# A change to a kernel

A Trainium2 kernel in raw Bass. Each change is traced through the code before it is run; then its result is given, and at the end why.

## The inputs

From the reference program:

~~~python
D_MODEL = 1024
BATCH = 1
SEQ = 1024
DEPTH = 1
DEC_BATCH = 1
DEC_SEQ = 64
PAST_LEN = 512
CHUNK = 64
Q_BLOCK = 128
N_MEM = 256
EPS = 1e-6
BRANCH_W = D_MODEL // 2
N_BRANCH = 3
SB_HEADS = 8
SB_DIM = BRANCH_W // SB_HEADS
SB_W = SB_HEADS * SB_DIM
GLA_HEADS = 4
GLA_DK = 64
GLA_DV = BRANCH_W // GLA_HEADS
GLA_K = GLA_HEADS * GLA_DK
GLA_V = GLA_HEADS * GLA_DV
GLA_RANK = 16
GLA_TAU = 16.0
MEM_HEADS = 4
MEM_DIM = BRANCH_W // MEM_HEADS
MEM_W = MEM_HEADS * MEM_DIM
SPLITS = (SB_W, SB_W, SB_W, GLA_K, GLA_K, GLA_V, GLA_RANK, GLA_V, MEM_W, N_BRANCH * D_MODEL)
IN_W = SB_W * 3 + GLA_K * 2 + GLA_V * 2 + GLA_RANK + MEM_W + N_BRANCH * D_MODEL
N_GROUPS = 4
EXPERTS_PER_GROUP = 8
N_EXPERTS = N_GROUPS * EXPERTS_PER_GROUP
TOP_K = 2
D_EXPERT = D_MODEL // 2
MOE_BLOCK = 128
kernel_name = 'hybrid_stream_sb_gla_hmoe_step'
~~~

The reference program's inputs, by name, type and shape:

~~~text
x_prompt: float32 [1, 1024, 1024]
x_sample: float32 [1, 64, 1024]
mem_prompt: float32 [1, 256, 1024]
cache_sb_k: float32 [1, 1, 512, 8, 64]
cache_sb_v: float32 [1, 1, 512, 8, 64]
state_gla: float32 [1, 1, 4, 64, 128]
cache_mem_k: float32 [1, 1, 256, 4, 128]
cache_mem_v: float32 [1, 1, 256, 4, 128]
norm_mix: float32 [1, 1024]
w_in: float32 [1, 1024, 6672]
w_gla_a2: float32 [1, 16, 256]
b_gla_a: float32 [1, 256]
gla_norm: float32 [1, 512]
norm_mem: float32 [1, 1024]
w_mem_kv: float32 [1, 1024, 1024]
w_branch: float32 [1, 3, 512, 1024]
w_out: float32 [1, 1024, 1024]
norm_ffn: float32 [1, 1024]
w_coarse: float32 [1, 1024, 4]
b_coarse: float32 [1, 4]
w_fine: float32 [1, 4, 1024, 8]
b_fine: float32 [1, 4, 8]
w_e_gate: float32 [1, 32, 1024, 512]
w_e_up: float32 [1, 32, 1024, 512]
w_e_down: float32 [1, 32, 512, 1024]
norm_final: float32 [1024]
~~~

## The kernel

This version passes the check below. Parts that the changes do not touch are left out, as marked.

~~~python
from contextlib import ExitStack
import concourse.bass as bass
from concourse import mybir
F32 = mybir.dt.float32
F32R = mybir.dt.float32r
BF16 = mybir.dt.bfloat16
I32 = mybir.dt.int32
U32 = mybir.dt.uint32
ACT = mybir.ActivationFunctionType
ALU = mybir.AluOpType
AX = mybir.AxisListType
P = 128
D = 1024
KC = D // P
SEQ, DEC = 1024, 64
T = SEQ + DEC
NT = 9
FULL = SEQ // P
# ... lines 19 to 22 left out
SBH, SBD = 8, 64
BW = 512
C_SQ, C_SK, C_SV = 0, 512, 1024
C_GQ, C_GK, C_GV = 1536, 1792, 2048
C_LR, C_GR, C_MQ, C_GT = 2560, 2576, 3088, 3600
RANK, TAU = 16, 16.0
# ... lines 29 to 33 left out
def rows_of(t):
    return P if t < FULL else DEC
class Stage(ExitStack):
# ... lines 37 to 40 left out
    def semaphore(self, name):
# ... lines 42 to 46 left out
def three_pass(nc, out, parts, opens=True, closes=True):
    for i, (wh, wl, xh, xl) in enumerate(parts):
        nc.tensor.matmul(out, wl, xh, start=(opens and i == 0), stop=False)
        nc.tensor.matmul(out, wh, xl, start=False, stop=False)
        last = nc.tensor.matmul(out, wh, xh, start=False, stop=(closes and i == len(parts) - 1))
    return last
def build(nc, io, stop_after=99):
# ... lines 54 to 57 left out
    w_in_k = w_in.rearrange("(k p) n -> p k n", p=P)
# ... lines 59 to 62 left out
    def at(name, shape, dt, off):
        uid[0] += 1
        return nc.alloc_sbuf_tensor_at(f"{name}_{uid[0]}", shape, dt, offset=BASE + off)
    BASE = 16512
    TW = T * 4
    XH, XL = 0, KC * TW
    OS = 2 * KC * TW
    OG, OM = OS + 4 * TW, OS + 8 * TW
    RING = OS + 12 * TW
    CON = RING + 9 * 4096
    R2 = CON + 4096
    END = 212800
    xhi = at("xhi", [P, KC, T], F32R, XH)
    xlo = at("xlo", [P, KC, T], F32R, XL)
# ... lines 77 to 85 left out
    glrT = at("glrT", [P, T], F32, R2)
    R3 = R2 + TW
    def sems(ctx, prefix, names):
        return [ctx.semaphore(f"{prefix}_{n}") for n in names.split()]
    HW = SBH // 2
    kTh = at("kTh", [P, HW, T], F32R, OG)
    kTl = at("kTl", [P, HW, T], F32R, OG + 4 * TW)
    vn = at("vn", [P, NT, BW], F32, OG + 8 * TW)
    Q0 = OG + 8 * TW + 18432
    qh = [at("qh", [P, T], F32R, Q0 + 2 * TW * i) for i in range(2)]
    ql = [at("ql", [P, T], F32R, Q0 + TW + 2 * TW * i) for i in range(2)]
    qbh = at("qbh", [P, P], F32R, R2 + 49152)
    qbl = at("qbl", [P, P], F32R, CON + 3360)
    assert Q0 + 4 * TW + 1024 <= CON
    whk = at("whk", [P, KC, BW], F32R, Q0)
    kn = at("kn", [P, BW], F32, Q0 + 16384)
    wrk = at("wrk", [P, KC, BW], F32, OS)
    wlk = at("wlk", [P, KC, BW], F32R, OS)
# ... lines 104 to 115 stand in the diff
    wlv = at("wlv", [P, KC, BW], F32R, R2 + 32768)
    ATT0, SUF0 = R2 + 16384, R2 + 32768
    attT = [at("attT", [P, 512], F32, SUF0 + off) for off in (4096, 10240, 12288, 14336)]
    over = at("over", [P, T - DEC], BF16, SUF0 + 8192)
    assert SUF0 + 16384 <= R2 + 49152
    vsh = [at("vsh", [P, 3, BW], F32, Q0 + 2 * TW), at("vsh", [P, 6, BW], F32, OS + TW)]
    cvsh = at("cvsh", [P, 4, P], F32, SUF0 + 6144)
    vcol = at("vcol", [P, HW, NT], F32, CON + 3200)
# ... lines 124 to 130 stand in the diff
    STEPS = [(7,), (6, 0), (3, "d"), (5, 1), (4, 2)]
    NS = len(STEPS)
    DSTEP = STEPS.index((3, "d"))
    steps = [(hp, xs) for hp in range(HW) for xs in STEPS]
    NR = len(steps)
# ... lines 136 to 144 left out
        return 1024 * u + (nblk(xs[0]) * P if x != xs[0] else 0)
    blocks = [[(x, j) for x in xs for j in (range(nblk(x)) if x != "d" else ["cache", "own"])] for _, xs in steps]
    fills = [[b[0:2], b[2:4], b[4:5], b[5:6]] if has_d(t) else [b[i:i + 2] for i in range(0, 8, 2)] for t, b in enumerate(blocks)]
# ... lines 148 to 163 stand in the diff
        tb = own.enter_context(nc.psum_tensor("turned", [P, 1024], F32))
        mix = own.enter_context(nc.psum_tensor("mixed", [P, 1024], F32))
        half = lambda t, i: t[:, 512 * i:512 * i + 512]
        def extent(t, i):
            return (DEC, P) if has_d(t) and i == 3 else (P, 512)
        OBK, PQ = half(mix, 0), half(mix, 1)
# ... lines 170 to 182 stand in the diff
            ctx, "vd", "early_in late_in last_in vcol_in vdiffed lastdiffed cvdiffed vlast vzeroed")
        block = ctx.enter_context(nc.Block())
# ... lines 185 to 191 left out
        bycol = lambda ap: ap.rearrange("p (k t) -> p k t", k=4)
        @block.sync
        def _(sp):
# ... lines 195 to 198 left out
            def weights(dst, c0, sem):
                for c in range(4):
                    sp.dma_start(dst[:, 2 * c:2 * c + 2, :], w_in_k[:, 2 * c:2 * c + 2, c0:c0 + BW]).then_inc(sem[c], 16)
            def column(x):
                row = vout[x * P + P - 1:x * P + P, :] if x < FULL else vouts[DEC - 1:DEC, :]
                sp.wait_ge(vstored, 16 * x + 16) if x < FULL else sp.wait_ge(vlast, 16)
                with nc.allow_non_contiguous_dma(reason="one value row as a column"):
                    sp.dma_start(vcol[:, :, x], row.rearrange("o (h p) -> p (o h)", p=P)).then_inc(vcol_in, 16)
            def cache_load(hp):
                C = slice(hp * P, (hp + 1) * P)
                sp.dma_start(cvsh[:, 1:4, :], cvf[P - 1:4 * P - 1, C].rearrange("(b p) c -> p b c", p=P)).then_inc(cv_in, 16)
                sp.dma_start(cvsh[1:113, 0, :], cvf[0:112, C]).then_inc(cv_in, 16)
                sp.dma_start(cvsh[113:P, 0, :], cvf[112:P - 1, C]).then_inc(cv_in, 16)
            def shift(dst, j0, j1, sem):
                sp.dma_start(dst[1:113, :, :], vn[0:112, j0:j1, :]).then_inc(sem, 16)
                sp.dma_start(dst[113:P, :, :], vn[112:P - 1, j0:j1, :]).then_inc(sem, 16)
                i0 = max(j0, 1)
                sp.dma_start(dst[0:1, i0 - j0:, :], vn[P - 1:P, i0 - 1:j1 - 1, :]).then_inc(sem, 16)
# ... lines 217 to 221 left out
            for t in range(NT):
# ... lines 223 to 225 left out
                if t + 2 == NT:
                    sp.wait_ge(normed, NT)
                    sp.dma_start(wrq[0][:, :, :], w_in_k[:, :, C_SQ:C_SQ + P]).then_inc(wq_in, 16)
                    sp.dma_start(cks[:, :, :], ckd[:, :, 0:P]).then_inc(ck_in, 16)
                    sp.dma_start(cvs[:, :, :], cvd[:, :, 0:P]).then_inc(cv_in, 16)
                if t:
                    column(t - 1)
                sp.wait_ge(kcopied, t + 1)
                sp.dma_start(kout[t * P:t * P + P, :] if t < FULL else kouts[:, :], kn[0:r, :]).then_inc(kstored, 16)
# ... lines 235 to 237 left out
                sp.wait_ge(vcopied, t + 1)
                sp.dma_start(vout[t * P:t * P + P, :] if t < FULL else vouts[:, :],
                             vn[0:r, t, :]).then_inc(vstored if t < FULL else vlast, 16)
            last = vsh[1][:, 5, :]
            sp.dma_start(last[1:49, :], vn[0:48, FULL, :]).then_inc(last_in, 16)
            sp.dma_start(last[49:DEC, :], vn[48:DEC - 1, FULL, :]).then_inc(last_in, 16)
# ... lines 244 to 252 stand in the diff
            for hp in range(HW - 1):
                sp.wait_ge(used, NF * (NS * hp + DSTEP + 1))
                sp.dma_start(cks[:, :, :], ckd[:, :, (hp + 1) * P:(hp + 2) * P]).then_inc(ck_in, 16)
                sp.dma_start(cvs[:, :, :], cvd[:, :, (hp + 1) * P:(hp + 2) * P]).then_inc(cv_in, 16)
                cache_load(hp + 1)
                q_load(hp + 2)
            sp.wait_ge(kstored, 16 * NT)
# ... lines 260 to 266 stand in the diff
            q_load(HW + 1)
        @block.gpsimd
        def _(pool):
# ... lines 270 to 280 left out
            def cache_differ(hp):
                pool.wait_ge(cv_in, 64 * hp + 64)
                nc.gpsimd.tensor_tensor(cvs[:, :, :], cvsh[:, :, :], cvs[:, :, :], ALU.subtract).then_inc(cvdiffed, 1)
            pool.wait_ge(masks, 1)
# ... lines 285 to 289 left out
            last.then_inc(qbuilt, 1)
            pool.wait_ge(kcopied, NT)
            pool.drain()
            nc.gpsimd.memset(vsh[0][0:1, 0, :], 0.0).then_inc(vzeroed, 1)
            pool.wait_ge(vprod, NT)
# ... lines 295 to 303 left out
            nc.gpsimd.tensor_tensor(vn[0:DEC, FULL, :], shifted(FULL)[0:DEC, :], vn[0:DEC, FULL, :],
                                    ALU.subtract).then_inc(lastdiffed, 1)
# ... lines 306 to 308 left out
        def _(pe):
            def turn_x(t):
                r = rows_of(t)
                pe.wait_ge(normed, t + 1)
                for q in range(2):
                    if t:
                        pe.wait_ge(xlow, 2 * t - 1 + q)
                    for k in range(4):
                        kk = 4 * q + k
                        last = nc.tensor.transpose(half(zz[0], q)[:, k * P:k * P + r],
                                                   xn[0:r, kk * P:(kk + 1) * P], ident[0:r, 0:r])
                    last.then_inc(xturned, 1)
            def keep(count):
# ... lines 322 to 334 stand in the diff
                last.then_inc(prod, 1)
            def turn_k(t):
                r = rows_of(t)
                pe.wait_ge(kcopied, t + 1)
                if t:
                    pe.wait_ge(klow, t)
                for hp in range(HW):
                    last = nc.tensor.transpose(OBK[:, hp * P:hp * P + r], kn[0:r, hp * P:(hp + 1) * P], ident[0:r, 0:r])
                last.then_inc(kturned, 1)
            def free_pq(e):
                i = events.index(e)
                if i and events[i - 1] in nth:
                    pe.wait_ge(palow, nth[events[i - 1]] + 1)
                elif i:
                    pe.wait_ge(glrd, events[i - 1][2] + 1)
            def query(b, g, q):
                c0, n = GROUPS[g]
# ... lines 352 to 359 stand in the diff
                pe.wait_ge(ck_in, 16 * hp + 16)
                if hp:
                    free_pq(("c", hp, 0))
                else:
                    pe.wait_ge(vcopied, FULL)
                for b in range(4):
                    last = nc.tensor.transpose(ckbank(hp)[:, b * P:(b + 1) * P], cks[:, b, :], ident[:, :])
                last.then_inc(ckturned, 1)
            def score(t):
# ... lines 369 to 391 left out
                if has_d(t):
                    pe.wait_ge(qbuilt, 1)
                    pe.wait_ge(palow, max(nth["c", hp, 0], nth["q", hp, 2]) + 1)
                    for c in range(2):
                        out = zz[0][:, 512:1024] if c == 0 else zz[1][:, 448:512]
                        for i in range(3):
                            q = (qbl, qbh, qbh)[i][:, :]
                            k = (ckTh, ckTl, ckTh)[i][:, :] if c == 0 else (kTh, kTl, kTh)[i][:, hp, SEQ:T]
# ... lines 400 to 404 left out
            def turn(t, i):
                hp, xs = steps[t]
                f = NF * t + i
                bank = half(tb, i % 2)
# ... lines 409 to 414 stand in the diff
                        for b in range(4):
                            a = key0(t, "d", 0) + b * P
                            last = nc.tensor.transpose(bank[:, b * P:(b + 1) * P], src[:, a:a + P], ident[:, :])
                    elif j == "own":
                        a = key0(t, "d", 0) + PAST
                        last = nc.tensor.transpose(bank[0:DEC, 0:P], src[:, a:a + DEC], ident[:, :])
# ... lines 421 to 426 left out
            def average(t, i):
                hp, xs = steps[t]
                src = attT[i]
# ... lines 430 to 469 left out
            K = lambda t: natural(t, whk, wlk, kwl, half(zz[1], t % 2), kcopied, kprod)
            V = lambda t: natural(t, whv, wlv, vwl, half(tb, t % 2), vcopied, vprod)
            for t in range(NT):
                K(t)
                if t + 1 < NT:
                    turn_x(t + 1)
# ... lines 476 to 482 stand in the diff
                query(0, 0, q)
            pe.wait_ge(masks, 1)
            pe.wait_ge(klow, NT)
            pe.wait_ge(vcopied, NT)
            for t in range(NR + 1):
                hp, i = t // NS, t % NS
                if t < NR:
                    if i < 3:
                        pe.wait_ge(palow, nth["q", hp, (2, 0, 1)[i]] + 1)
# ... lines 492 to 504 left out
        def _(act):
# ... lines 506 to 514 left out
                act.wait_ge(inverted, t + 1)
                nc.scalar.activation(stat[0:r, 2:3], stat[0:r, 1:2], ACT.Sqrt).then_inc(rooted, 1)
            def x_high(t):
# ... lines 518 to 523 stand in the diff
                act.wait_ge(sem[c], 16)
                nc.scalar.activation(dst[:, 2 * c:2 * c + 2, :], src[:, 2 * c:2 * c + 2, :], ACT.Copy).then_inc(done, 1)
            def k_copy(t):
                act.wait_ge(kprod, t + 1)
                if t:
# ... lines 529 to 544 stand in the diff
                if b < HW:
                    if b == 1:
                        act.wait_ge(vdiffed, FULL)
                    last = nc.scalar.activation(qh[b % 2][:, c0:c0 + n], PQ[:, 0:n], ACT.Copy, scale=SBD ** -0.5)
                    if g == 2:
                        if b:
                            act.wait_ge(scored, 2 * (NS * (b - 1) + DSTEP) + 2)
                        for u in range(2):
                            R = slice(64 * u, 64 * u + 64)
# ... lines 554 to 560 stand in the diff
            def rest(t):
                for u in range(2):
                    act.wait_ge(scored, 2 * t + u + 1)
# ... lines 564 to 566 left out
                    nc.scalar.activation(sfx[t % 2][:, o:o + w], zz[u][:, z0:z0 + w], ACT.Sigmoid, scale=-1.0).then_inc(sdone, 1)
            def evacuate(t, i):
# ... lines 569 to 573 left out
                nc.scalar.activation(attT[i][0:r, 0:w], half(tb, i % 2)[0:r, 0:w], ACT.Copy).then_inc(tcopied, 1)
# ... lines 575 to 592 left out
            for t in range(NT):
                k_copy(t)
                if t + 1 < NT:
                    x_high(t + 1)
                if t + 2 < NT:
                    square(t + 2)
# ... lines 599 to 605 stand in the diff
                    q_split(0)
            q_high(0, 0)
            for t in range(NR + 1):
                hp, i = t // NS, t % NS
                before, amid = slots[t]
# ... lines 611 to 613 left out
                else:
                    if t < NR:
# ... lines 616 to 620 left out
                high(amid)
                if t == 0:
                    q_split(1)
# ... lines 624 to 631 stand in the diff
                r = rows_of(t)
                ve.wait_ge(squared, t + 1)
                nc.vector.tensor_scalar(stat[0:r, 1:2], stat[0:r, 0:1], EPS, None, ALU.add)
# ... lines 635 to 639 left out
                nc.vector.scalar_tensor_tensor(out=xn[0:r, :], in0=xt[0:r, :], scalar=stat[0:r, 2:3], in1=gmix[0:r, :],
                                               op0=ALU.mult, op1=ALU.mult).then_inc(normed, 1)
            def x_low(t):
# ... lines 643 to 648 stand in the diff
            def w_low(dst, src, hi, c, high, done):
                ve.wait_ge(high, c + 1)
                nc.vector.tensor_tensor(dst[:, 2 * c:2 * c + 2, :], src[:, 2 * c:2 * c + 2, :],
                                        hi[:, 2 * c:2 * c + 2, :].bitcast(F32), ALU.subtract).then_inc(done, 1)
# ... lines 653 to 659 stand in the diff
                    ve.wait_ge(vstored, 16 * FULL)
                    ve.wait_ge(early_in, 48)
                elif j == 2:
                    ve.wait_ge(late_in, 48)
                nc.vector.tensor_tensor(vn[:, j, :], shifted(j), vn[:, j, :], ALU.subtract).then_inc(vdiffed, 1)
            def k_low(t):
                r = rows_of(t)
                ve.wait_ge(khigh, t + 1)
                nc.vector.tensor_tensor(kTl[:, :, t * P:t * P + r], bycol(OBK)[:, :, 0:r],
# ... lines 669 to 675 stand in the diff
                    ve.wait_ge(pahigh, nth["q", b, g] + 1)
                    last = nc.vector.scalar_tensor_tensor(out=ql[b % 2][:, c0:c0 + n], in0=PQ[:, 0:n], scalar=SBD ** -0.5,
                                                          in1=qh[b % 2][:, c0:c0 + n].bitcast(F32), op0=ALU.mult,
                                                          op1=ALU.subtract)
                    if g == 2:
                        for u in range(2):
                            R = slice(64 * u, 64 * u + 64)
                            last = nc.vector.scalar_tensor_tensor(out=qbl[R, R], in0=PQ[R, SEQ - c0:n], scalar=SBD ** -0.5,
                                                                  in1=qbh[R, R].bitcast(F32), op0=ALU.mult,
                                                                  op1=ALU.subtract)
                    last.then_inc(palow, 1)
            def c_low(hp):
                ve.wait_ge(pahigh, nth["c", hp, 0] + 1)
                nc.vector.tensor_tensor(ckTl[:, :], ckbank(hp), ckTh[:, :].bitcast(F32), ALU.subtract).then_inc(palow, 1)
# ... lines 690 to 721 left out
            nc.vector.tensor_copy(identb[:, :], ident[:, :]).then_inc(masks, 1)
# ... lines 723 to 734 left out
            for t in range(NT):
                if t + 1 < NT:
                    x_low(t + 1)
                if t + 2 < NT:
# ... lines 739 to 746 stand in the diff
                    q_split(0)
            for j in range(4):
# ... lines 749 to 751 left out
            for t in range(NR + 2):
                hp, i = t // NS, t % NS
                if t >= 2:
                    collect(t - 2)
                before, amid = slots[t] if t <= NR else ([], [])
# ... lines 757 to 759 left out
                else:
                    if t < NR:
                        scan(t, 0)
                    low(before)
                if t < NR:
                    scan(t, 1)
                low(amid)
                if t == 0:
# ... lines 768 to 775 stand in the diff
    units = [(b, g) for b, (kind, i) in enumerate(BLOCKS[:-1]) for g in range(1 if kind in ("mk", "mv") else 3)]
    first = {kind: units.index((b, 0)) for b, kind in enumerate(BLOCKS[:-1])}
# ... lines 778 to 784 left out
    assert f + 13824 <= CON
# ... lines 786 to 823 left out
    with ExitStack() as own, Stage(nc) as ctx:
        pj2, qk, ub, ob = [own.enter_context(nc.psum_tensor(n, [P, 1024], F32)) for n in ("gproj", "gpair", "gupd", "gout")]
        QB = [qk[:, 0:512], qk[:, 512:1024], ub[:, 0:512], ub[:, 512:1024], qk[:, 0:512]]
        TB, VB = ob[:, 0:512], [ob[:, 512:1024], qk[:, 512:1024], ub[:, 0:512]]
        half = lambda t, i: t[:, 512 * i:512 * i + 512]
        both = lambda t: t[:, :].rearrange("p (h c) -> p h c", h=2)
        ctx.held += [w2_in, biases, gains]
        consts, g_in0, g_in1, g_in2, g_high, g_low, projected, drained, ranked, shifted, ln_done, scanned, grown, \
            qd_ready, kd_ready, ke_ready, turned, copied, paired, masked, updated, advanced, attended, squared, summed, logd, \
            rooted, normed, siged, siled, stored, st_in = sems(
                ctx, "gl", "consts g_in0 g_in1 g_in2 g_high g_low projected drained ranked shifted ln_done scanned grown "
                "qd_ready kd_ready ke_ready turned copied paired masked updated advanced attended squared summed logd "
                "rooted normed siged siled stored st_in")
        row0, row1, mgain_in, msquared, mrooted, mnormed, mturned, mhigh, mlow, cache_in, scored, peaked, expd, scaled, \
            tturned, tcopied, outed, out_read, mstored = sems(
# ... lines 839 to 850 left out
        rbanks = [half(qk, 0), half(qk, 1), half(ub, 0)]
        @block.sync
        def _(sp):
            def load(b):
# ... lines 855 to 858 left out
                sp.dma_start(graw[b % 3][:, :, :], (wkv if kind in ("mk", "mv") else w_in_k)[:, :, c0:c0 + P]).then_inc(g_in[b % 3], 16)
# ... lines 860 to 918 left out
            pool.drain()
            pool.sem_inc(consts, 1)
# ... lines 921 to 931 stand in the diff
                memory = BLOCKS[b][0] in ("mk", "mv")
                c0, n = (0, NMEM) if memory else GROUPS[g]
                wh, wl = (ghi[b % 2], glo[b % 3]) if b else (whq, wlq)
# ... lines 935 to 940 left out
                high = (lambda k: mhi[k // 4][:, k % 4, :]) if memory else (lambda k: xhi[:, k, c0:c0 + n])
# ... lines 942 to 946 left out
            def turn(p, kind, g):
# ... lines 948 to 958 left out
                src = ke if kind == "k" else vT[(3 * (2 * p + "ab".index(kind)) + g) % 4]
# ... lines 960 to 965 left out
            def pair(p, t):
# ... lines 967 to 1037 left out
            def memory_head(h):
# ... lines 1039 to 1054 left out
                def weigh(g):
                    c0, n = WIDE[g]
                    pe.wait_ge(tcopied, 7 * h + [4, 6, 7][g])
                    src = mn if g < 2 else cm
# ... lines 1059 to 1148 left out
        def _(act):
            nc.scalar.preload_act_table_set("natural_log_exp_and_others")
            def w_high(b):
                act.wait_ge(g_in[b % 3], 16 * ((b - 1) // 3) + 16)
                nc.scalar.activation(ghi[b % 2][:, :, :], graw[b % 3][:, :, :], ACT.Copy).then_inc(g_high, 1)
            def drain(j):
# ... lines 1155 to 1186 left out
                nc.scalar.activation(dst, half(pj2, j % 2)[:, 0:n], ACT.Copy, scale=scale).then_inc(drained, 1)
# ... lines 1188 to 1242 left out
            def memory_high(t):
                for q in range(2):
                    act.wait_ge(mturned, 2 * t + q + 1)
                    nc.scalar.activation(mhi[q][:, :, t * P:(t + 1) * P], fours(QB[2 * t + q]), ACT.Copy).then_inc(mhigh, 1)
            def memory_head(h):
# ... lines 1248 to 1265 left out
                for g, (c0, n) in enumerate(WIDE):
                    act.wait_ge(outed, 3 * h + g + 1)
                    nc.scalar.activation(o_mem[:, h, c0:c0 + n], VB[g][:, 0:n], ACT.Copy).then_inc(out_read, 1)
# ... lines 1269 to 1309 left out
        def _(ve):
            nc.vector.memset(stat[:, 10:11], EPS)
            ve.drain()
            def w_low(b):
                ve.wait_ge(g_high, b)
                nc.vector.tensor_tensor(glo[b % 3][:, :, :], graw[b % 3][:, :, :], ghi[b % 2][:, :, :].bitcast(F32),
                                        ALU.subtract).then_inc(g_low, 1)
# ... lines 1317 to 1321 left out
            def scan(p):
# ... lines 1323 to 1328 left out
                nc.vector.tensor_tensor(blk(la[:, :]), blk(bs[:, :])[:, :, CH - 1:CH].to_broadcast([P, NCH, CH]),
                                        blk(bs[:, :]), ALU.subtract).then_inc(scanned, 1)
# ... lines 1331 to 1344 left out
            def copy(p, kind, g):
# ... lines 1346 to 1351 left out
                dst, src = ken if kind == "k" else gvn, half(ub, e % 2)
# ... lines 1353 to 1364 left out
            def advance(p, t):
# ... lines 1366 to 1370 left out
                for u in range(rows_of(t) // CH):
                    c = 2 * t + u
                    src, dst = (c, c + 1) if c < 16 else (17, 18)
                    ve.drain()
                    nc.vector.scalar_tensor_tensor(out=S[:, dst, :], in0=S[:, src, :], scalar=dec[:, p, c:c + 1],
                                                   in1=half(ub, u)[:, 0:P], op0=ALU.mult, op1=ALU.add).then_inc(advanced, 1)
# ... lines 1377 to 1425 left out
            def memory_low(t):
                for q in range(2):
                    ve.wait_ge(mhigh, 2 * t + q + 1)
                    nc.vector.tensor_tensor(mlo[q][:, :, t * P:(t + 1) * P], fours(QB[2 * t + q]),
                                            mhi[q][:, :, t * P:(t + 1) * P].bitcast(F32), ALU.subtract).then_inc(mlow, 1)
            def memory_head(h):
# ... lines 1432 to 1446 left out
                def turn(q):
                    ve.wait_ge(tturned, 7 * h + 3 + q)
                    n = 2 * P if q < 4 else DEC
                    src = TB.rearrange("p (m c) -> p m c", m=2)[:, :, 0:n]
                    nc.vector.tensor_copy(pT[:, :, 2 * q * P:2 * q * P + n], src).then_inc(tcopied, 1)
# ... lines 1452 to 1521 left out
    STEPS = 3 * KC
# ... lines 1523 to 1591 left out
    pair = at("pair", [P, NT, 2], F32, f + 3168)
# ... lines 1593 to 1605 left out
    RAW, HI = 8, 6
# ... lines 1607 to 1659 left out
    with Stage(nc) as ctx:
        g_in0, g_in1, b_in0, b_in1, g_high, g_low, b_high, b_low, o_high, o_low, projected, gated, branched, weighed, \
            merged, cleared = sems(ctx, "mx", "g_in0 g_in1 b_in0 b_in1 g_high g_low b_high b_low o_high o_low projected "
                                   "gated branched weighed merged cleared")
        wo_in = sems(ctx, "wo", "0 1 2 3 4 5 6 7")
        router_in, gain_in, wo_high, wo_low, x0, x1, thigh, tlow, mixed, hdone, sq_done, rooted, ndone, hturned, ncopied, \
            logged, picked, ranked, taken, placed, listed, filled, consts, kept0, kept1, expd, counted, found, again, halved, offset, gained, lastcopied, asked = sems(
# ... lines 1667 to 1669 left out
        named, f0, f1, xturned, xhigh, xlow, used, high, lowed, silued, multiplied, gturned, hhigh, hlow, emptied, s0, s1, lefthalf, halfout, \
            *loaded = sems(ctx, "x", "named f0 f1 xturned xhigh xlow used high lowed silued multiplied gturned hhigh hlow "
                           "emptied s0 s1 lefthalf halfout " + " ".join(f"l{i}" for i in range(RAW)))
        more_t, more_in, more_g, more_u, more_d, more_turned, more_copied, more_hidden, more_silued, more_mult, more_hturned, \
            more_hcopied, more_down, more_read, more_out, passed = sems(
                ctx, "o", "t in g u d turned copied hidden silued mult hturned hcopied down read out passed")
        norm_in, diagonal, summed, added, inverted, finished, returned, closed, written, part_sum, part_square, eps_added = sems(
# ... lines 1677 to 1707 left out
        def _(sp):
            for i in range(STEPS):
# ... lines 1710 to 1713 left out
                if i >= 2:
                    sp.dma_start(graw[i % 2][:, :, :], w_in_k[:, :, c0:c0 + P]).then_inc(g_in[i % 2], 16)
# ... lines 1716 to 1845 left out
        def _(pe):
# ... lines 1847 to 1856 left out
            def part(i):
                n, u = i // KC, i % 2
                pe.wait_ge(b_low, i + 1)
                pe.wait_ge(o_low, 4 * n + 4)
                for g, (c0, m) in enumerate(GROUPS):
                    if i:
                        pe.wait_ge(weighed, 3 * i - 2 + g)
                    three_pass(nc, bbanks[g][:, 0:m], [
                        (bhi[u][:, c, :], blo[u][:, c, :], ohi[:, c, c0:c0 + m], olo[n][:, c, c0:c0 + m])
                        for c in range(4)]).then_inc(branched, 1)
            def project(n, half, k0, k1):
# ... lines 1868 to 1877 left out
                for k in range(k0, k1):
                    if n == 0 and half == 0:
                        pe.wait_ge(wo_low, k + 1)
                    if n == FULL:
                        pair, out = tile_h[u][:, k, 0:2 * DEC], hbanks[u][half][:, :]
# ... lines 1883 to 1987 left out
            def up(n, kind, bank):
                if n:
                    pe.wait_ge(silued if kind == "g" else multiplied, n)
                for h in range(2):
# ... lines 1992 to 1994 left out
                    wh, wl = fours(hig[q % HI]), fours(low[q % RAW])
# ... lines 1996 to 2009 left out
            def down(n, h0=0, h1=2):
# ... lines 2011 to 2013 left out
                for h in range(h0, h1):
                    q = place["d", n, h]
                    pe.wait_ge(lowed, q + 1)
                    wh, wl = twos(hig[q % HI]), twos(low[q % RAW])
                    for c in range(2):
                        bank, cols = ([Z0, Z1] if n < NE - 1 else [PA, PB])[c], slice(c * 512, c * 512 + 512)
# ... lines 2020 to 2088 left out
        def _(act):
            def w_high(i):
                u = i % 2
                act.wait_ge(g_in[u], 16 * (i // 2))
                nc.scalar.activation(ghi[u][:, :, :], graw[u][:, :, :], ACT.Copy).then_inc(g_high, 1)
            def wb_high(i):
                u = i % 2
                act.wait_ge(b_in[u], 16 * (i // 2) + 16)
                nc.scalar.activation(bhi[u][:, :, :], braw[u][:, :, :], ACT.Copy).then_inc(b_high, 1)
            def o_split(n):
                if n:
                    act.wait_ge(branched, 3 * KC * n)
                for c in range(4):
                    nc.scalar.activation(ohi[:, c, :], branch[n][:, c, :], ACT.Copy).then_inc(o_high, 1)
            def sigmoid(i):
                for g, (c0, m) in enumerate(GROUPS):
# ... lines 2105 to 2108 left out
                    src = gbanks[g] if i else sg[g]
# ... lines 2110 to 2319 left out
        def _(ve):
# ... lines 2321 to 2558 left out
            def slots():
# ... lines 2560 to 2614 left out
            def add(t):
# ... lines 2616 to 2668 left out
    arrays, io = {}, {}
# ... lines 2670 to 2672 left out
        io[name] = nc.dram_tensor(f"in_{name}_dram", a.shape, _mybir.dt.from_np(a.dtype), kind="ExternalInput").ap()
# ... lines 2674 to 2678 left out
~~~

## The check

Each version is built for the chip and then run in the instruction-level simulator with its race detector on. The run must end, and the outputs must be finite and agree with the reference within bounds. A version can fail by a data race, a semaphore race, a deadlock, NaN or inf, wrong values, a read of memory that it has not written, or a refusal by the build. The simulator fills memory that was never written with NaN and refuses most reads of bytes that still belong to an earlier tile.

## Change 1, to the kernel above

~~~diff
--- before.py
+++ after.py
@@ -104,12 +104,15 @@
     gmix = at("gmix", [P, D], F32, R2)
     xn = at("xn", [P, D], F32, R2 + 4096)
     xt = at("xt", [P, D], F32, R2 + 8192)
+    xlast = at("xlast", [P, KC, P], F32R, R2 + 4096)
     cks = at("cks", [P, 4, P], F32, R2)
     cvs = at("cvs", [P, 4, P], F32, R2 + 2048)
     ckTh = at("ckTh", [P, 512], F32R, R2 + 4096)
     ckTl = at("ckTl", [P, 512], F32R, R2 + 6144)
     wrq = [at("wrq", [P, KC, P], F32, off) for off in (R2 + 8192, R2 + 32768)]
     wlq = at("wlq", [P, KC, P], F32R, R2 + 8192)
+    lraw = at("lraw", [P, KC, RANK], F32, R2 + 32768)
+    lpair = at("lpair", [P, KC + 3, 2 * RANK], F32R, R2 + 33280)
     whq = at("whq", [P, KC, P], F32R, R2 + 12288)
     whv = at("whv", [P, KC, BW], F32R, R2 + 16384)
     wrv = at("wrv", [P, KC, BW], F32, R2 + 32768)
@@ -124,7 +127,7 @@
     shifted = lambda j: vsh[j // 3 > 0][:, j - 3 * (j // 3 > 0), :]
     neverd = at("neverd", [P, DEC], BF16, CON + 2816)
     identb = at("identb", [P, P], BF16, CON + 2944)
-    w2c = [at("w2c", [RANK, P], F32, CON - 1024 + 512 * p) for p in range(2)]
+    w2c = [at("w2c", [2 * RANK, P], F32, CON - 1024 + 512 * p) for p in range(2)]
     bat = at("bat", [P, 2], F32, R2 + 49664)
     gnt = at("gnt", [P, 4], F32, R2 + 49696)
     w2_in, biases, gains = [nc.alloc_semaphore(name=f"gl_{n}") for n in ("w2_in", "biases", "gains")]
@@ -148,16 +151,16 @@
     NF = 4
     def part(b, g, q0, q1):
         return [("q", b, g, q) for q in range(q0, q1)]
-    slots = [(part(0, 1, 0, 2), part(0, 1, 2, 4)), ([], part(1, 0, 0, 2)), (part(1, 0, 2, 4), []),
+    slots = [(part(0, 1, 0, 4), [("c", 0, 0, 0)]), ([], part(1, 0, 0, 2)), (part(1, 0, 2, 4), []),
              (part(1, 2, 0, 2), part(1, 2, 2, 4)), (part(1, 1, 0, 2), part(1, 1, 2, 4))]
     for hp in range(1, HW - 1):
         b = hp + 1
         slots += [([("c", hp, 0, 0)], part(b, 0, 0, 2)), (part(b, 0, 2, 3), part(b, 0, 3, 4)), (part(b, 2, 0, 2), part(b, 2, 2, 4)),
                   (part(b, 1, 0, 1), part(b, 1, 1, 2)), (part(b, 1, 2, 3), part(b, 1, 3, 4))]
-    slots += [([("c", HW - 1, 0, 0)], part(HW, 0, 0, 2)), (part(HW, 0, 2, 3), part(HW, 0, 3, 4)), (part(HW, 1, 0, 1), part(HW, 1, 1, 2)),
-              ([], part(HW, 1, 2, 3)), ([], part(HW, 1, 3, 4)), (part(HW, 2, 0, 3), part(HW, 2, 3, 4))]
+    slots += [([("c", HW - 1, 0, 0)], part(HW, 0, 0, 2)), ([], part(HW, 0, 2, 4)), (part(HW, 1, 0, 1), part(HW, 1, 1, 2)),
+              ([], part(HW, 1, 2, 3)), ([], part(HW, 1, 3, 4)), (part(HW, 2, 0, 4), [])]
     ends = lambda slot: [e[:3] for e in slot if e[0] == "c" or e[3] == 3]
-    events = [("q", 0, 2), ("c", 0, 0), ("q", 0, 0)] + [e for pair in slots for slot in pair for e in ends(slot)]
+    events = [("q", 0, 2), ("q", 0, 0)] + [e for pair in slots for slot in pair for e in ends(slot)]
     nth = {e: i for i, e in enumerate(e for e in events if e[:2] != ("q", HW))}
     with ExitStack() as own, Stage(nc) as ctx:
         zz = [own.enter_context(nc.psum_tensor(f"scores{i}", [P, 1024], F32)) for i in range(2)]
@@ -170,13 +173,13 @@
         ckbank = lambda hp: PQ if hp else half(tb, 1)
         place_in_block = lambda b, g: ([1, 2, 0] if b == 0 else [0, 2, 1] if b < HW else [0, 1, 2])[g]
         gain_in, x_in, const, squared, inverted, rooted, normed, xturned, xhigh, xlow, kwh, kwl, vwh, vwl, \
-            kprod, vprod, kcopied, vcopied, kturned, khigh, klow, kstored, vstored, masks = sems(
+            kprod, vprod, kcopied, vcopied, kturned, khigh, klow, kstored, vstored, masks, halved = sems(
                 ctx, "kv", "gain_in x_in const squared inverted rooted normed xturned xhigh xlow kwh kwl vwh vwl kprod vprod "
-                "kcopied vcopied kturned khigh klow kstored vstored masks")
+                "kcopied vcopied kturned khigh klow kstored vstored masks halved")
         wk_in = sems(ctx, "wk", "0 1 2 3")
         wv_in = sems(ctx, "wv", "0 1 2 3")
-        wq_in, ck_in, cv_in, qwh, qwl, qprod, ckturned, pahigh, palow, glrd, qbuilt = sems(
-            ctx, "q", "wq_in ck_in cv_in qwh qwl qprod ckturned pahigh palow glrd qbuilt")
+        wq_in, lr_in, ck_in, cv_in, qwh, qwl, qprod, ckturned, pahigh, palow, glrd, qbuilt = sems(
+            ctx, "q", "wq_in lr_in ck_in cv_in qwh qwl qprod ckturned pahigh palow glrd qbuilt")
         scored, sdone, scanned, tfilled, tcopied, used, ocopied, overlaid = sems(
             ctx, "sb", "scored sdone scanned tfilled tcopied used ocopied overlaid")
         early_in, late_in, last_in, vcol_in, vdiffed, lastdiffed, cvdiffed, vlast, vzeroed = sems(
@@ -244,9 +247,15 @@
             sp.dma_start(last[0:1, :], cvf[PAST - 1:PAST, :]).then_inc(last_in, 16)
             cache_load(0)
             def q_load(b):
-                c0 = C_SQ + b * P if b < HW else C_LR if b == HW else C_GQ
-                sp.wait_ge(qwl, b)
-                sp.dma_start(wrq[1][:, :, :], w_in_k[:, :, c0:c0 + P]).then_inc(wq_in, 16)
+                c0 = C_SQ + b * P if b < HW else C_GQ
+                if b <= HW:
+                    sp.wait_ge(qwl, b)
+                else:
+                    sp.wait_ge(qprod, 3 * HW)
+                if b == HW:
+                    sp.dma_start(lraw[:, :, :], w_in_k[:, :, C_LR:C_LR + RANK]).then_inc(lr_in, 16)
+                else:
+                    sp.dma_start(wrq[b < HW][:, :, :], w_in_k[:, :, c0:c0 + P]).then_inc(wq_in, 16)
             sp.wait_ge(vprod, NT)
             q_load(1)
             column(FULL)
@@ -260,7 +269,9 @@
             sp.wait_ge(vstored, 16 * FULL)
             sp.wait_ge(vlast, 16)
             for p in range(2):
-                sp.dma_start(w2c[p][:, :], io["w_gla_a2"][0, :, p * P:(p + 1) * P]).then_inc(w2_in, 16)
+                for copy in range(2):
+                    sp.dma_start(w2c[p][RANK * copy:RANK * copy + RANK, :],
+                                 io["w_gla_a2"][0, :, p * P:(p + 1) * P]).then_inc(w2_in, 16)
             with nc.allow_non_contiguous_dma(reason="a few hundred scalars, once"):
                 sp.dma_start(bat[:, :], io["b_gla_a"][0, :].rearrange("(h p) -> p h", p=P)).then_inc(biases, 16)
                 sp.dma_start(gnt[:, :], io["gla_norm"][0, :].rearrange("(h p) -> p h", p=P)).then_inc(gains, 16)
@@ -322,13 +333,17 @@
                 for _ in range(count):
                     nc.tensor.transpose(OBK[:, 0:P], ident[:, :], ident[:, :])
             def natural(t, wh, wl, split, bank, copied, prod):
-                c0 = min(t * P, T - P)
+                c0 = t * P
                 pe.wait_ge(xlow, 2 * t + 2)
                 if t >= 2:
                     pe.wait_ge(copied, t - 1)
                 for k in range(KC):
                     if t == 0 and k % 2 == 0:
                         pe.wait_ge(split, k // 2 + 1)
+                    if t == FULL:
+                        nc.tensor.matmul(bank, xlast[:, k, :], wl[:, k, :], start=(k == 0), stop=False)
+                        last = nc.tensor.matmul(bank, xlast[:, k, :], wh[:, k, :], start=False, stop=(k == KC - 1))
+                        continue
                     nc.tensor.matmul(bank, xhi[:, k, c0:c0 + P], wl[:, k, :], start=(k == 0), stop=False)
                     nc.tensor.matmul(bank, xlo[:, k, c0:c0 + P], wh[:, k, :], start=False, stop=False)
                     last = nc.tensor.matmul(bank, xhi[:, k, c0:c0 + P], wh[:, k, :], start=False, stop=(k == KC - 1))
@@ -352,8 +367,13 @@
                 if q == 0:
                     pe.wait_ge(qwl, b + 1)
                     free_pq(("q", b, g))
-                last = three_pass(nc, PQ[:, 0:n], [(whq[:, k, :], wlq[:, k, :], xhi[:, k, c0:c0 + n], xlo[:, k, c0:c0 + n])
-                                                   for k in range(2 * q, 2 * q + 2)], q == 0, q == 3)
+                for k in range(2 * q, 2 * q + 2) if b == HW else []:
+                    w = lpair[:, k:k + 4, :].rearrange("p k c -> p (k c)")
+                    nc.tensor.matmul(PQ[:, 0:n], w, xlo[:, k, c0:c0 + n], start=(k == 0), stop=False)
+                    last = nc.tensor.matmul(PQ[:, 0:n], w, xhi[:, k, c0:c0 + n], start=False, stop=(k == KC - 1))
+                if b < HW:
+                    last = three_pass(nc, PQ[:, 0:n], [(whq[:, k, :], wlq[:, k, :], xhi[:, k, c0:c0 + n], xlo[:, k, c0:c0 + n])
+                                                       for k in range(2 * q, 2 * q + 2)], q == 0, q == 3)
                 if q == 3:
                     last.then_inc(qprod, 1)
             def turn_cache(hp):
@@ -409,6 +429,8 @@
                 if f >= 2:
                     pe.wait_ge(tcopied, f - 1)
                 pe.wait_ge(scanned, scans_upto(t))
+                if t == 0 and i == 1:
+                    pe.wait_ge(palow, nth["c", 0, 0] + 1)
                 src = sfx[t % 2]
                 for m, (x, j) in enumerate(fills[t][i]):
                     if j == "cache":
@@ -476,7 +498,6 @@
                 else:
                     for q in range(4):
                         query(0, 2, q)
-                    turn_cache(0)
                 V(t)
                 turn_k(t)
             for q in range(4):
@@ -518,6 +539,8 @@
                 r = rows_of(t)
                 for q in range(2):
                     act.wait_ge(xturned, 2 * t + q + 1)
+                    if t == FULL:
+                        nc.scalar.activation(xlast[:, 4 * q:4 * q + 4, 0:DEC], bycol(half(zz[0], q))[:, :, 0:DEC], ACT.Copy)
                     nc.scalar.activation(xhi[:, 4 * q:4 * q + 4, t * P:t * P + r], bycol(half(zz[0], q))[:, :, 0:r],
                                          ACT.Copy).then_inc(xhigh, 1)
             def w_high(dst, src, sem, c, done):
@@ -529,16 +552,26 @@
                     act.wait_ge(kturned, t)
                     act.wait_ge(kstored, 16 * t)
                 src = half(zz[1], t % 2)
-                nc.scalar.activation(kn[0:rows_of(t), :], src if t < FULL else src[P - DEC:P, :], ACT.Copy).then_inc(kcopied, 1)
+                nc.scalar.activation(kn[0:rows_of(t), :], src if t < FULL else src[P - DEC:P, :],
+                                     ACT.Copy).then_inc(kcopied if t < FULL else halved, 1)
+            def v_half():
+                act.wait_ge(vprod, NT)
+                nc.scalar.activation(vn[0:DEC, FULL, :], half(tb, FULL % 2)[P - DEC:P, :], ACT.Copy).then_inc(halved, 1)
             def k_high(t):
                 r = rows_of(t)
                 act.wait_ge(kturned, t + 1)
                 nc.scalar.activation(kTh[:, :, t * P:t * P + r], bycol(OBK)[:, :, 0:r], ACT.Copy).then_inc(khigh, 1)
             def q_split(b):
-                act.wait_ge(wq_in, 16 * b + 16)
+                if b == HW:
+                    act.wait_ge(lr_in, 16)
+                else:
+                    act.wait_ge(wq_in, 16 * min(b + 1, HW + 1))
+                if b == HW:
+                    nc.scalar.activation(lpair[:, 0:KC, 0:RANK], lraw[:, :, :], ACT.Copy).then_inc(qwh, 1)
+                    return
                 if b:
-                    act.wait_ge(qprod, 3 * b)
-                nc.scalar.activation(whq[:, :, :], wrq[b > 0][:, :, :], ACT.Copy).then_inc(qwh, 1)
+                    act.wait_ge(qprod, 3 * min(b, HW))
+                nc.scalar.activation(whq[:, :, :], wrq[0 < b < HW][:, :, :], ACT.Copy).then_inc(qwh, 1)
             def q_high(b, g):
                 c0, n = GROUPS[g]
                 act.wait_ge(qprod, 3 * b + place_in_block(b, g) + 1)
@@ -554,7 +587,7 @@
                             last = nc.scalar.activation(qbh[R, R], PQ[R, SEQ - c0:n], ACT.Copy, scale=SBD ** -0.5)
                     last.then_inc(pahigh, 1)
                 else:
-                    nc.scalar.activation(glrT[:, c0:c0 + n], PQ[:, 0:n], ACT.Copy).then_inc(glrd, 1)
+                    nc.scalar.activation(glrT[0:2 * RANK, c0:c0 + n], PQ[0:2 * RANK, 0:n], ACT.Copy).then_inc(glrd, 1)
             def c_high(hp):
                 act.wait_ge(ckturned, hp + 1)
                 nc.scalar.activation(ckTh[:, :], ckbank(hp), ACT.Copy).then_inc(pahigh, 1)
@@ -599,7 +632,7 @@
                     root(t + 2)
                 if t + 1 == NT:
                     q_high(0, 2)
-                    c_high(0)
+                    v_half()
                     nc.scalar.preload_act_table_set("sigmoid_and_others")
                 k_high(t)
                 if t + 2 == NT:
@@ -624,8 +657,8 @@
                 if t:
                     evacuate(t - 1, 2)
                     evacuate(t - 1, 3)
-                if i == NS - 1 and hp + 2 <= HW or t == NR:
-                    q_split(hp + 2 if t < NR else HW + 1)
+                if i == NS - 1 and hp + 2 <= HW or t == NS * (HW - 1) + 1:
+                    q_split(hp + 2)
         @block.vector
         def _(ve):
             def invert(t):
@@ -643,6 +676,9 @@
                 r = rows_of(t)
                 for q in range(2):
                     ve.wait_ge(xhigh, 2 * t + q + 1)
+                    if t == FULL:
+                        nc.vector.tensor_tensor(xlast[:, 4 * q:4 * q + 4, DEC:P], bycol(half(zz[0], q))[:, :, 0:DEC],
+                                                xhi[:, 4 * q:4 * q + 4, SEQ:T].bitcast(F32), ALU.subtract)
                     nc.vector.tensor_tensor(xlo[:, 4 * q:4 * q + 4, t * P:t * P + r], bycol(half(zz[0], q))[:, :, 0:r],
                                             xhi[:, 4 * q:4 * q + 4, t * P:t * P + r].bitcast(F32),
                                             ALU.subtract).then_inc(xlow, 1)
@@ -653,7 +689,14 @@
             def v_copy(t):
                 ve.wait_ge(vprod, t + 1)
                 src = half(tb, t % 2)
-                nc.vector.tensor_copy(vn[0:rows_of(t), t, :], src if t < FULL else src[P - DEC:P, :]).then_inc(vcopied, 1)
+                if t < FULL:
+                    nc.vector.tensor_copy(vn[:, t, :], src).then_inc(vcopied, 1)
+                else:
+                    ve.wait_ge(halved, 2)
+                    nc.vector.tensor_tensor(vn[0:DEC, t, :], src[0:DEC, :], vn[0:DEC, t, :], ALU.add).then_inc(vcopied, 1)
+            def k_join():
+                ve.wait_ge(halved, 1)
+                nc.vector.tensor_tensor(kn[0:DEC, :], half(zz[1], FULL % 2)[0:DEC, :], kn[0:DEC, :], ALU.add).then_inc(kcopied, 1)
             def differ(j):
                 if j == 0:
                     ve.wait_ge(vzeroed, 1)
@@ -669,7 +712,11 @@
                                         kTh[:, :, t * P:t * P + r].bitcast(F32), ALU.subtract).then_inc(klow, 1)
             def q_split(b):
                 ve.wait_ge(qwh, b + 1)
-                nc.vector.tensor_tensor(wlq[:, :, :], wrq[b > 0][:, :, :], whq[:, :, :].bitcast(F32), ALU.subtract).then_inc(qwl, 1)
+                if b == HW:
+                    nc.vector.tensor_tensor(lpair[:, 0:KC, RANK:2 * RANK], lraw[:, :, :], lpair[:, 0:KC, 0:RANK].bitcast(F32),
+                                            ALU.subtract).then_inc(qwl, 1)
+                    return
+                nc.vector.tensor_tensor(wlq[:, :, :], wrq[0 < b < HW][:, :, :], whq[:, :, :].bitcast(F32), ALU.subtract).then_inc(qwl, 1)
             def q_low(b, g):
                 c0, n = GROUPS[g]
                 if b < HW:
@@ -739,8 +786,8 @@
                     invert(t + 2)
                     norm(t + 2)
                 if t + 1 == NT:
+                    k_join()
                     q_low(0, 2)
-                    c_low(0)
                 v_copy(t)
                 k_low(t)
                 if t + 2 == NT:
@@ -768,8 +815,8 @@
                     q_split(1)
                     for j in range(5, FULL):
                         differ(j)
-                if i == NS - 1 and hp + 2 <= HW or t == NR:
-                    q_split(hp + 2 if t < NR else HW + 1)
+                if i == NS - 1 and hp + 2 <= HW or t == NS * (HW - 1) + 1:
+                    q_split(hp + 2)
     BLOCKS = [("q", 0), ("k", 0), ("v", 0), ("v", 1), ("q", 1), ("k", 1), ("v", 2), ("v", 3), ("r", 0), ("r", 1), ("r", 2), ("r", 3)]
     BLOCKS += [(kind, h) for h in range(4) for kind in ("mq", "mk", "mv")] + [("gate", 0), ("gate", 1)]
     COLS = {"q": C_GQ, "k": C_GK, "v": C_GV, "r": C_GR, "mq": C_MQ, "mk": 0, "mv": BW, "gate": C_GT}
@@ -921,11 +968,11 @@
         @block.tensor
         def _(pe):
             def rank(p):
-                pe.wait_ge(w2_in, 32)
+                pe.wait_ge(w2_in, 64)
                 if p:
                     pe.wait_ge(shifted, p)
                 for g, (c0, n) in enumerate(WIDE):
-                    last = nc.tensor.matmul(rbanks[g][:, 0:n], w2c[p][:, :], glrT[0:RANK, c0:c0 + n], start=True, stop=True)
+                    last = nc.tensor.matmul(rbanks[g][:, 0:n], w2c[p][:, :], glrT[0:2 * RANK, c0:c0 + n], start=True, stop=True)
                 last.then_inc(ranked, 1)
             def unit(j, k0=0, k1=KC):
                 b, g = units[j]
~~~

### Trace

1. Hunks in order.
 - New names: xlast at R2+4096, lraw at R2+32768, lpair at R2+33280. w2c grows to 32 partitions.
 - Slots and events are reordered: `("c",0,0)` goes to slot 0's second half, and HW parts move.
 - Semaphores halved and lr_in are new.
 - q_load gets an lraw branch and a `wrq[0]` branch. w2c gets four DMAs.
 - natural(8) uses xlast with two matmuls per k. query(HW) uses lpair.
 - turn(0,1) gains a palow wait. turn_cache(0), c_high(0) and c_low(0) leave the tile loop.
 - x_high/x_low(8) fill xlast. k_copy(8), v_half, k_join and v_copy(8) split and add tile 8.
 - q_split(HW) and q_split(HW+1) change, glrT is written on 32 rows, and rank uses K=32 and waits for 64.

2. Does xlast destroy xn before it is read? Both are 4096 bytes at R2+4096. ACT's q=0 write fills blocks 0..3, bytes 0..2047, after `xturned` 17. The q=0 transposes, the readers of xn columns 0..511, are then complete. PE's q=1 transposes read bytes 2048..4095, which ACT touches only after 18. VectorE's columns 64..127 wait for `xhigh` 17 and 18. Disjoint bytes settle this one.

3. Who writes all of xlast before K(8)? ACT writes columns 0..63 ahead of the xhi copy that increments xhigh. VectorE writes 64..127 ahead of the xlow increment. K(8) waits `xlow, 2 * t + 2` = 18. Both PSUM banks are read by ACT, then by VectorE behind xhigh, so they do not collide.

4. Values of tile 8: rows 0..63 of the bank get xh·wl + xh·wh, and rows 64..127 get xl·wl + xl·wh. ACT copies rows 64..127 to `kn[0:DEC]`, and `k_join` adds rows 0..63. One input is PSUM and one SBUF, which VectorE may take. The sum is the complete product.

5. halved: ACT alone increments it, k_copy(8) to 1 and v_half to 2. VectorE waits 1, then 2. kcopied reaches 9 in k_join. vcopied reaches 9 in v_copy(8). No wait can be met by a different engine's increment.

6. Does the t=8 trip deadlock?
 - PE: K(8), query(0,2), V(8), turn_k(8).
 - ACT: k_copy(8), q_high(0,2), v_half, k_high(8).
 - VectorE: k_join, q_low(0,2), v_copy(8), k_low(8).
 v_half needs vprod 9, which PE issues before turn_k waits for kcopied 9, itself from k_join at the head of VectorE's trip. V(8) needs only vcopied 7. The trip completes. The store of kn waits for kcopied 9, and k_copy(8) still waits for kstored 128 and kturned 8.

7. Are banks free afterwards? k_join reads half(zz[1],0); turn_k(8) waits for kcopied 9 before PE reaches the scores. v_half and v_copy read half(tb,0), and PE waits vcopied NT before the step loop. ACT and VectorE are serialized by halved.

8. ckTh and ckTl cover R2+4096..8192, the bytes of xlast. c_high(0) now waits for ckturned 1, from turn_cache(0) in slot 0. It follows V(8) on PE, and the Trainium skill's tensor-engine page says matmuls complete in program order, so the xlast reads are finished.

9. The event list becomes q02=0, q00=1, q01=2, c00=3, then q10=4. The old waits adapt through nth:
 - query(0,0) waits palow 1.
 - query(0,1) waits palow 2.
 - query(1,0) waits palow 4.
 - score(2) waits max(3,0)+1 = 4.
 place_in_block for b=0 gives the same order 2, 0, 1. Steps 0, 1 and 2 wait 1, 2 and 3. The dispatch lines of slots are left out; the visible ends of each slot keep one order.

10. ckbank(0) is half(tb,1). turn_cache(0) waits vcopied 8, so V(7)'s bank is read. turn(0,0) uses half 0. turn(0,1) reuses half 1 without a tcopied wait (f=1), and the added `palow, nth["c", 0, 0] + 1` = 4 covers both ACT's and VectorE's reads. ACT and VectorE reach c00 in their own t=0 second half, so no cycle appears.

11. lraw and lpair sit inside wrq[1] (R2+32768..36864): lraw 512 bytes, lpair 11·128 = 1408 bytes, to R2+34688. q_load(4) waits qwl 4, so both readers of wrq[1] for block 3 are finished. ACT waits lr_in 16, and VectorE waits qwh 5. PE waits qwl 5. attT starts at SUF0+4096, beyond.

12. Who writes lpair blocks 8..10? For k=5,6,7 `lpair[:, k:k+4, :]` reads them, and nothing writes them by that name. Their bytes, R2+34304..34688, were filled by q_load(1..3) into wrq[1], all partitions, and ordered through wq_in, qwh and qwl. They are finite weights. They enter only output columns 32..127, hence PQ rows 32..127, while q_high reads `PQ[0:2 * RANK]`. Columns 0..31 are always block k: 16 high, 16 low. The rubbish rows are discarded.

13. q_load(5): qprod 12 means every query with b<4 has read wlq, which shares R2+8192 with wrq[0]. wq_in counts 16, 32, 48, 64, 80; q_split(5) waits 16·min(6,5)=80, and ACT also waits qprod 12. `0 < 5 < 4` is false, giving wrq[0] on both engines. Trips: q_split(2), (3), (4) at t=4, 9, 14 and (5) at t=16. qprod 12 is made by slots through t=14. The sync queue before q_load(5) waits for early stores, `qwl` up to 4 and `used` 52, from step 12. No hang.

14. glrT: HW group 0 still drains in slot 16, group 1 in slot 19. Group 2 drains in slot 20's first half, after its queries there; the DSTEP of the last pair is step 17. free_pq for HW groups 1 and 2 waits glrd 1 and 2. Nothing printed in the later stage reads rows above 31.

15. w2c: four DMAs give 64, matching `w2_in, 64`. Both row halves hold the same w2, so K=32 sums high and low parts. Its bytes, CON-1024..CON, overlap kn, whose stores are awaited by kstored 144 and whose last transposes precede the awaited `used`.

16. No fault is found. The riskiest access is PE's read of lpair blocks 8..10, closed by wrq[1]'s ordered DMA contents and by `PQ[0:2 * RANK, 0:n]`. Next is the reuse of half(tb,1), closed by the palow wait. What remains open is the left-out dispatch lines and any builder objection to F32R bytes filled under another name. The forecast is a pass.

Verdict before the run: it passes the check (chance of passing: 82 in 100).

### Result

The version read memory that it had not written, or went out of bounds.

~~~text
RuntimeError: Attempt to read data for sbuf tensor lpair_38_86 (id: 43) accessed memory that's potentially conflicting with
  - wrq_35_83 (line 65, 
~~~

## Trying a fix

Step 12 found this access but passed it. `lpair_38_86` (id 43) is the reader's tensor; `wrq_35_83` is `wrq[1]`, allocated through line 65; the message is cut there. Ordered, finite bytes are not enough: blocks 8..10 need writes as `lpair`, placed before ACT's `qwh` increment.

~~~diff
--- before.py
+++ after.py
@@ -568,4 +568,6 @@
                     act.wait_ge(wq_in, 16 * min(b + 1, HW + 1))
                 if b == HW:
+                    for u in range(2):
+                        nc.scalar.activation(lpair[:, KC:KC + 3, RANK * u:RANK * u + RANK], lraw[:, 0:3, :], ACT.Copy)
                     nc.scalar.activation(lpair[:, 0:KC, 0:RANK], lraw[:, :, :], ACT.Copy).then_inc(qwh, 1)
                     return
~~~

Two copies fill both halves of blocks 8..10 with finite `lraw` values, after `lr_in` 16 and before `qwh` 5. VectorE's `qwl` 5 carries the order to PE. No count or allocation changes, and the discarded PSUM rows stay finite. The remaining risk is a second fault behind the first, in the later queries or in `rank`, or an ownership check coarser than the strided writes. A pass is likely. Chance of passing: 84 in 100.

The patched version passed the check.

The run confirms that, with blocks 8..10 written as `lpair`, the version passes the check; it was not run on a chip. The patch removes the refused read by adding two small ScalarE copies in `q_split`; no part of the change is lost. It only quiets the check: the rows of `PQ` that `q_high` reads have the same values with and without it. The try's "placed before ACT's `qwh` increment" is one sufficient place: a VectorE write ahead of the `qwl` increment would also be ordered before PE. The printed code shows no second place: both column halves of `xlast` are written.

## Why change 1 failed

The rule comes from the stated check: most reads of bytes that still belong to an earlier tile are refused, this matmul's among them, whatever becomes of the result. The refused access is likely the k = 5 matmul of `query` with b == HW, the first whose four-block slice reaches block 8. Before the change these lines read `whq` and `wlq`, which `q_split` wrote in full.

By the code a chip would not be harmed (not run): the stale bytes are finite weights whose DMA was awaited, and `PQ[0:2 * RANK, 0:n]` drops the rows they reach. Only the checker objects.

The trace in hindsight. Step 12 went wrong. It found the exact place and wrote "nothing writes them by that name", then closed it with "They are finite weights" and "The rubbish rows are discarded". That argument settles the numerical result, not the check. Setting `KC + 3` in the allocation against the two writes ending at `KC`, and against `k:k + 4` at k = 5..7, decides the case before any run.

Step 16 repeated the error: it called the access "closed by wrq[1]'s ordered DMA contents" and then left "F32R bytes filled under another name" open as a builder objection. The stated rule belongs to the simulator and was already decisive. The byte ranges in steps 11 and 12, the events in step 9 and the counts in step 13 recount correctly, and the patched version passed with all of them unchanged.

To carry over. When a change pads a tile so that a wide stationary slice can run past its real blocks, check that every padded block is written under that tile's own name before the read. The same holds for most other reads that are wider than the writes made under the tile's own name: discarding what the stale bytes produce does not satisfy a checker that tracks which tile owns them.
